# Encoder with four feed-forward stages and two memory-attention mixing layers

A Trainium2 kernel in raw Bass, and a series of changes to it. Each change is traced through the code, then its result is given.

The kernel walks through `STAGES`, four feed-forward stages with key, memory, `z` and output projections between them, and keeps the running activations in `h`. SyncE streams weights into the three `w_raw` slots, ScalarE copies them to a rounded `w_hi`, and VectorE subtracts to get `w_lo`. TensorE transposes activations into PSUM banks, ScalarE and VectorE split them into `tr_hi` and `tr_lo`, and `three` sums three products for each pair of operands. Order between engines comes only from counted semaphores such as `x_landed`, `turned`, `scaled`, `split_hi`, `split_lo` and `h_ready`. The opening of the first stage has its own path, in which the first quarter of `x` is handled two chunks at a time through `first_turned`, `first_scaled`, `first_x_hi` and `first_x_lo`.

## The inputs

The reference program's inputs, by name, type and shape:

~~~text
x: float32 [1, 256, 1024]
mem: float32 [1, 256, 1024]
positions: int32 [1, 256]
ffn1_norm: float32 [2, 1024]
ffn1_w_gate_up: float32 [2, 1024, 5632]
ffn1_w_down: float32 [2, 2816, 1024]
mix_norm: float32 [2, 1024]
w_in: float32 [2, 1024, 1024]
w_out: float32 [2, 1024, 1024]
pool_w: float32 [1, 4, 192, 192]
pool_scale: float32 [1, 768]
attn_q_norm: float32 [1, 64]
attn_sinks: float32 [1, 12]
kv_norm: float32 [1024]
w_kv: float32 [1024, 512]
k_norm: float32 [64]
mem_norm: float32 [2, 1024]
w_mem_kv: float32 [2, 1024, 512]
mem_q_norm: float32 [2, 64]
mem_k_norm: float32 [2, 64]
ffn2_norm: float32 [2, 1024]
ffn2_w_gate_up: float32 [2, 1024, 5632]
ffn2_w_down: float32 [2, 2816, 1024]
~~~

## The kernel

This version passes the check below. Parts that the changes do not touch are left out, as marked.

~~~python
from contextlib import ExitStack
import numpy as np
import concourse.bass as bass
from concourse import mybir
F32 = mybir.dt.float32
F32R = mybir.dt.float32r
I32 = mybir.dt.int32
ALU = mybir.AluOpType
ACT = mybir.ActivationFunctionType
AX = mybir.AxisListType
P = 128
D = 1024
S = 256
NT = S // P
KC = D // P
FF = ((8 * D // 3 + 127) // 128) * 128
FB = 256
STEPS = FF // FB
HD = 64
MIXER = 768
NHA = MIXER // HD
KVH = 4
GQA = NHA // KVH
MEMH = 4
GROUPS = 4
GW = MIXER // GROUPS
GC = GW // 2
WINDOWS = (2, 4, 8, 16)
CHUNK = 64
ROT = HD // 4
RH = ROT // 2
EPS = 1e-6
NEG_INF = -1e30
SM_SCALE = HD ** -0.5
SLOTS = 3
WARM_PRODUCTS = (7, 3)
MAGIC = 1.5 * 2.0 ** 23
SUM_BANK = 0
GU_BANK = 4
TR_BANK = 6
PT_BANK = 4
O_BANK = 6
GAINED = (1, 0)
FIRST_BANKS = (SUM_BANK, TR_BANK + 1)
def two_pi_parts():
    a = np.floor(2 * np.pi * 2 ** 9) / 2 ** 9
    b = np.floor((2 * np.pi - a) * 2 ** 22) / 2 ** 22
    return float(a), float(b), float(2 * np.pi - a - b)
STAGES = [("ffn0", 0), ("mkv0", 2), ("z0", 4), ("out0", 4), ("ffn1", 0), ("kv", 2),
          ("ffn2", 0), ("mkv1", 2), ("z1", 4), ("out1", 4), ("ffn3", 0)]
def weight_slots():
    used = [0] * SLOTS
    base = 0
    units = {}
    for name, n in STAGES:
        if n == 0:
            a, b, c = (base % SLOTS, (base + 1) % SLOTS, (base + 2) % SLOTS)
            units[name, "gate"] = [(a, used[a]), (b, used[b])]
            units[name, "down"] = (c, used[c])
            units[name, "end"] = (a, used[a] + STEPS)
            units[name, 0], units[name, 1] = units[name, "gate"]
            used[a] += STEPS + 1
            used[b] += STEPS
# ... lines 64 to 72 left out
UNIT = weight_slots()
FOLLOWING = {name: after for (name, _), (after, _) in zip(STAGES, STAGES[1:] + [(None, 0)])}
GAIN_ROWS = [("ffn1_norm", 0, 2), ("mem_norm", 2, 2), ("mix_norm", 4, 2), ("ffn2_norm", 6, 2), ("kv_norm", 8, 1)]
GAINS = 9
FIRST_GAINS = 2
WEIGHT_GAIN = {"mkv0": 2, "mkv1": 3}
SPLIT_GAIN = {"H0": 0, "H45": 1, "H2": 4, "H7": 5, "H3": 6, "H8": 7, "K45": 8}
SUMS = ["H0", "M", "H2", "H3", "H45", "H7", "H8"]
TURNS = ["H0", "M", "H2", "Y0", "H3", "H45", "H7", "Y1", "H8"]
SCALES = ["H0", "H2", "H3", "K45", "H45", "H7", "H8"]
SPLITS = ["H0", "M", "H2", "Y0", "H3", "K45", "H45", "H7", "Y1", "H8"]
SPLIT_INTO = {"M": "side", "Y0": "y", "Y1": "y", "K45": "y"}
STEP_OF = {"H0": 0, "H2": 1, "H3": 2, "H45": 3, "H7": 4, "H8": 5}
HEADNORMS = ["mk0", "mq0", "k1", "mk1", "qa1", "qm1"]
HEADREADY = ["mk0", "k1", "mk1", "qa1", "qm1"]
HEADTS = [("mk0", 0, 6, 0), ("mq0", 0, 0, 1), ("k1", 0, 6, 2), ("mk1", 0, 4, 3),
          ("qa1", 0, 6, 4), ("qa1", 1, 4, 4), ("qm1", 1, 4, 5), ("qm1", 0, 6, 4)]
ROUNDS = [("mem", 0, 0, MEMH, 2 * P), ("mem", 1, 0, MEMH, 2 * P),
          ("band", 0, 0, 8, P), ("band", 1, 0, 8, P), ("band", 0, 8, 4, P), ("band", 1, 8, 4, P),
          ("mem", 0, 0, MEMH, 2 * P), ("mem", 1, 0, MEMH, 2 * P)]
LAYER_ROUNDS = [(0, 2), (2, 8)]
SMALL_LOADS = 18
SOFT = 1024
# ... lines 96 to 117 left out
def encoder_kernel(nc, a, out):
    with ExitStack() as ctx:
        def sb(name, shape, dt=F32):
            return ctx.enter_context(nc.sbuf_tensor(name, shape, dt))
        def sem(name):
            return ctx.enter_context(nc.semaphore(name))
        ps = ctx.enter_context(nc.psum_tensor("ps", [P, 8, 512], F32))
# ... lines 125 to 242 left out
        def all_used(eng, unit):
            s, c = unit
            eng.wait_ge(weights_used[s], c * 2 + 2)
        def product_done(eng, t, first_done, count, unit):
            if t == 0:
                eng.wait_ge(first_done, count)
            else:
                all_used(eng, unit)
        SUM_STAGES = ["ffn0", "out0", "ffn1", "ffn2", "out1", "ffn3"]
        SUM_BASE = [0, 3, 5, 8, 11, 13]
# ... lines 253 to 255 left out
                if (t, b) == (1, 1):
                    all_used(eng, UNIT[name, "end"])
                else:
                    eng.wait_ge(sum_done, SUM_BASE[r] + 2 * t + b + 1)
            elif t == 0:
                eng.wait_ge(sum_done, SUM_BASE[r] + b + 1)
            else:
                all_used(eng, UNIT[name, 2 * b + 1])
        def half(w, b):
            return w[:, 2 * b:2 * b + 2, :]
        def split_no(name):
            return SPLITS.index(name) + 1
        def turn_no(name):
            return TURNS.index("H45" if name == "K45" else name) + 1
        def scale_no(name, t, b):
            return SCALES.index(name) + 1 - (b == 0)
        def first_two_chunks(part):
            k = 2 * part
            return (ps[:, FIRST_BANKS[part], k * P:(k + 2) * P].rearrange("p (k t) -> p k t", k=2),
                    scaled_view(0, 0)[:, k:k + 2, :], tr_hi["main"][:, k:k + 2, 0:P], tr_lo["main"][:, k:k + 2, 0:P],
                    gain_col[:, SPLIT_GAIN["H0"] * KC + k:SPLIT_GAIN["H0"] * KC + k + 2])
        def scaled_view(t, b):
            return z[:, t, b * 512:(b + 1) * 512].rearrange("p (k t) -> p k t", k=4)
        def row_scale(name, t):
            c = SUMS.index(name) * NT + t
            return row_rs[:, c:c + 1]
        def row_scaled_no(name, t):
            return SUMS.index(name) * NT + t + 1
        def head_view(name):
            src = {"mk": mkv_sb[:, :, 0:MEMH * HD], "k": kv_sb[:, :, 0:KVH * HD],
                   "mq": z[:, :, MIXER:D], "qa": z[:, :, 0:8 * HD], "qm": z[:, :, 8 * HD:D]}[name[:-1]]
            return src.rearrange("p t (n d) -> p t n d", d=HD)
        def turn_bank(name, t, b):
            return TR_BANK + 1 if name == "M" else SUM_BANK + 2 * t + b
        def turned_view(name, t, b):
            return ps[:, turn_bank(name, t, b), :].rearrange("p (k t) -> p k t", k=4)
        def score_view(r):
            kind, t, h0, nh, width = ROUNDS[r]
            flat = ps[:, 2 * (r % 2):2 * (r % 2) + 2, :].rearrange("p b n -> p (b n)")
            return flat[:, 0:nh * width].rearrange("p (n k) -> p n k", n=nh)
        def scale_view(r):
            kind, t, h0, nh, width = ROUNDS[r]
            if r < LAYER_ROUNDS[0][1]:
                return head_rs[:, HEADNORMS.index("mq0"), t * MEMH:(t + 1) * MEMH]
            if kind == "mem":
                return head_rs[:, HEADNORMS.index("qm1"), 8 * t + 4:8 * t + 8]
            return head_rs[:, HEADNORMS.index("qa1" if h0 == 0 else "qm1"), 8 * t:8 * t + nh]
        def probs_view(r):
            kind, t, h0, nh, width = ROUNDS[r]
            return probs[:, r % 2, 0:nh * width].rearrange("p (n k) -> p n k", n=nh)
        x_dram = a["x"][0].rearrange("(t p) d -> p t d", p=P)
        block = ctx.enter_context(nc.Block())
        @block.sync
        def _(sp):
# ... lines 310 to 315 left out
            def load(unit, b, parts, turn=0):
                s, c = unit
                if not isinstance(turn, int) or c + turn > 0:
                    sp.wait_ge(lo_ready[s], (c + turn) * 2 + (b - 1))
                for dst, src in parts:
                    sp.dma_start(dst, src).then_inc(raw_landed[s][b], 16)
            def load_gate_up(name, i):
                for j in range(2):
                    unit = UNIT[name, "gate"][j]
                    for b in range(2):
                        k = 4 * j + 2 * b
                        load(unit, b, [(half(w_raw[unit[0]], b)[:, :, g * FB:(g + 1) * FB],
                                        w_gu[name][:, k:k + 2, g, bass.ds(i * FB, FB)]) for g in range(2)], i)
            def load_down(name, i, unit=None):
                turn = i if unit is None else 0
                unit = UNIT[name, "down"] if unit is None else unit
                for b in range(2):
                    load(unit, b, [(half(w_raw[unit[0]], b)[:, n, :],
                                    w_dn[name][:, bass.ds(i * 2 + b, 1), n * 512:(n + 1) * 512].rearrange("p c d -> p (c d)"))
                                   for n in range(2)], turn)
            def load_dense(name, m):
                w = dense[name].rearrange("(k p) n -> p k n", p=P)
                n, j = m // 2, m % 2
                for b in range(2):
                    load(UNIT[name, m], b, [(w_raw[UNIT[name, m][0]][:, kk, :],
                                             w[:, 4 * j + kk, n * 512:(n + 1) * 512]) for kk in (2 * b, 2 * b + 1)])
            def first_two(name):
                if name.startswith("ffn"):
                    load_gate_up(name, 0)
                else:
                    load_dense(name, 0)
                    load_dense(name, 1)
            def load_first(k):
                sp.dma_start(w_raw[UNIT["ffn0", k // 4][0]][:, k % 4, :].rearrange("p (j f) -> p j f", j=2),
                             w_gu["ffn0"][:, k, :, 0:FB]).then_inc(first_landed[k], 16)
            def load_x(t, b):
                sp.dma_start(h[:, t, b * 512:(b + 1) * 512],
                             x_dram[:, t, b * 512:(b + 1) * 512]).then_inc(x_landed[t][b], 16)
            load_x(0, 0)
            for k in range(4):
                load_first(k)
            load_x(0, 1)
            load_first(4)
            load_x(1, 1)
            for k in range(5, KC):
                load_first(k)
            for name, n in STAGES:
                if n == 0:
                    load_gate_up(name, 1)
                    load_down(name, 0)
                    if name == "ffn0":
                        sp.dma_start(ycat[:, :, :], a["mem"][0].rearrange("(t p) d -> p t d", p=P)).then_inc(mem_landed, 16)
                    with sp.Fori(2, STEPS) as i:
                        load_gate_up(name, i)
                        load_down(name, i - 1)
                    load_down(name, STEPS - 1, UNIT[name, "end"])
                    if FOLLOWING[name] is not None:
                        first_two(FOLLOWING[name])
                else:
                    for m in range(2, n):
                        load_dense(name, m)
                    first_two(FOLLOWING[name])
            out_dram = out[0].rearrange("(t p) d -> p t d", p=P)
            for t in range(NT):
                for b in range(2):
                    sp.wait_ge(h_ready[t][b], 6)
                    sp.dma_start(out_dram[:, t, b * 512:(b + 1) * 512],
                                 h[:, t, b * 512:(b + 1) * 512]).then_inc(out_landed, 16)
            sp.wait_ge(out_landed, 16 * 2 * NT)
        @block.gpsimd
        def _(pool):
            step = [0]
            def link(ins):
                step[0] += 1
                ins.then_inc(pool_step, 1)
                pool.wait_ge(pool_step, step[0])
            def row_roots(name):
                for t in range(NT):
                    c = SUMS.index(name) * NT + t
                    pool.wait_ge(row_summed, c + 1)
                    link(nc.gpsimd.tensor_scalar(row_ms[:, c:c + 1], row_ss[:, c:c + 1], 1.0 / D, EPS, ALU.mult, ALU.add))
                    nc.gpsimd.tensor_tensor(row_rs[:, c:c + 1], row_ms[:, c:c + 1], minus_half[:, 0:1],
                                            ALU.pow).then_inc(row_scaled, 1)
# ... lines 399 to 432 left out
            for name, first, n in GAIN_ROWS[1:]:
                src = a[name].rearrange("l (k p) -> (l k) p", p=P) if n == 2 else a[name].rearrange("(k p) -> k p", p=P)
                row = (first - FIRST_GAINS) * KC
                pool.dma_start(gain_rows[1][row:row + n * KC, :], src).then_inc(gains_landed[1], 16)
            assert len(small) == SMALL_LOADS
            for i, (dst, src) in enumerate(small):
                pool.wait_ge(gu_done, 3 + i // 2)
                pool.dma_start(dst, src).then_inc(consts_landed, 16)
            row_roots("M")
            row_roots("H2")
# ... lines 443 to 453 left out
        def _(act):
            def high(stage, unit, j, halves=(0, 1), turn=0):
                s, c = unit
                landings = 32 if s == UNIT["ffn0", "down"][0] else 0
                for b in halves:
                    act.wait_ge(raw_landed[s][b], (c + turn) * 32 + landings)
                    if not isinstance(turn, int) or c + turn > 0:
                        act.wait_ge(weights_used[s], (c + turn) * 2 + (b - 1))
                    if stage not in WEIGHT_GAIN:
                        ins = nc.scalar.copy(half(w_hi[s], b), half(w_raw[s], b))
                    else:
                        for kk in (2 * b, 2 * b + 1):
                            g = WEIGHT_GAIN[stage] * KC + 4 * j + kk
                            ins = nc.scalar.activation(w_hi[s][:, kk, :], w_raw[s][:, kk, :], ACT.Copy,
                                                       scale=gain_col[:, g:g + 1])
                    ins.then_inc(hi_ready[s], 1)
            def high_first(k):
                s, _ = UNIT["ffn0", k // 4]
                act.wait_ge(first_landed[k], 16)
                nc.scalar.copy(w_hi[s][:, k % 4, :], w_raw[s][:, k % 4, :]).then_inc(hi_ready[s] if k % 2 else first_hi, 1)
            def high_unit(name, m, halves=(0, 1)):
                high(name, UNIT[name, m], m % 2, halves)
            def row_sum(name, t):
                src = ycat if name == "M" else h
                c = SUMS.index(name) * NT + t
                if name == "M":
                    act.wait_ge(mem_landed, 16)
                elif name == "H0":
                    act.wait_ge(x_landed[t][0], 16)
                    act.wait_ge(x_landed[t][1], 16)
                else:
                    act.wait_ge(h_ready[t][0], STEP_OF[name])
                    act.wait_ge(h_ready[t][1], STEP_OF[name])
                if c > 0:
                    act.wait_ge(row_summed, c)
                nc.scalar.activation(squares, src[:, t, :], ACT.Square,
                                     accum_out=row_ss[:, c:c + 1]).then_inc(row_summed, 1)
            def split(name, t, b):
                if name in SCALES:
                    act.wait_ge(scaled[t][b], scale_no(name, t, b))
                    src = scaled_view(t, b)
                else:
                    act.wait_ge(turned[t][b], turn_no(name))
                    src = turned_view(name, t, b)
                nc.scalar.copy(tr_hi[SPLIT_INTO.get(name, "main")][:, 4 * b:4 * b + 4, t * P:(t + 1) * P],
                               src).then_inc(split_hi[t][b], 1)
            def silu(f, c, t, norm):
                s, used = UNIT[f"ffn{f}", "gate"][1]
                if t == 0:
                    act.wait_ge(gu_done, f * STEPS + c + 1)
                else:
                    act.wait_ge(weights_used[s], (used + c) * 2 + 2)
                if isinstance(c, int) and c == 0:
                    act.wait_ge(row_scaled, row_scaled_no(norm, t))
                nc.scalar.activation(silu_g[:, t, :], ps[:, GU_BANK + t, 0:FB], ACT.Silu,
                                     scale=row_scale(norm, t)).then_inc(silu_ready, 1)
            def actT_high(e):
                act.wait_ge(act_turned, e + 1)
                nc.scalar.copy(actT_hi[:, :, :, :].rearrange("p c t n -> p (c t n)"),
                               ps[:, TR_BANK, :]).then_inc(actT_hi_ready, 1)
            def split_first(part):
                act.wait_ge(first_scaled, part + 1)
                nc.scalar.copy(first_two_chunks(part)[2], first_two_chunks(part)[1]).then_inc(
                    first_x_hi if part == 0 else split_hi[0][0], 1)
            def split_gained():
                t, b = GAINED
                act.wait_ge(turned[t][b], turn_no("H0"))
                for k in range(4):
                    g = SPLIT_GAIN["H0"] * KC + 4 * b + k
                    ins = nc.scalar.activation(tr_hi["main"][:, 4 * b + k, t * P:(t + 1) * P], turned_view("H0", t, b)[:, k, :],
                                               ACT.Copy, scale=gain_col[:, g:g + 1])
                ins.then_inc(split_hi[t][b], 1)
            def ffn(f, norm, after, behind=None):
                name = f"ffn{f}"
                gate = UNIT[name, "gate"]
                e0 = f * STEPS
                def step(c, first=False, mem=False):
                    if not first:
                        high(name, UNIT[name, "down"], None, turn=c - 1)
                    if first and f == 0:
                        high(name, gate[0], 0, (0,), turn=c + 1)
                    silu(f, c, 0, norm)
                    if first and f == 0:
                        high(name, gate[0], 0, (1,), turn=c + 1)
                    if not first:
                        actT_high(e0 + c - 1)
                    if mem:
                        split("M", 0, 0)
                    if not first or f > 0:
                        high(name, gate[0], 0, turn=c + 1)
                    silu(f, c, 1, norm)
                    if mem:
                        split("M", 0, 1)
                    high(name, gate[1], 1, turn=c + 1)
                    if mem:
                        act.wait_ge(gains_turned, 2)
                        nc.scalar.copy(gain_col[:, FIRST_GAINS * KC:GAINS * KC],
                                       ps[:, TR_BANK, 0:(GAINS - FIRST_GAINS) * KC]).then_inc(gains_ready, 1)
                        split("M", 1, 0)
                        split("M", 1, 1)
                        row_sum("M", 0)
                        row_sum("M", 1)
                step(0, first=True)
                step(1, mem=f == 0)
                if behind is not None:
                    behind()
                with act.Fori(2, STEPS - 1) as i:
                    step(i)
                last = STEPS - 1
                high(name, UNIT[name, "down"], None, turn=last - 1)
                silu(f, last, 0, norm)
                actT_high(e0 + last - 1)
                high(name, UNIT[name, "end"], None)
                silu(f, last, 1, norm)
                if FOLLOWING[name] is not None:
                    high_unit(FOLLOWING[name], 0)
                act.wait_ge(act_turned, e0 + last + 1)
                nc.scalar.copy(endT_hi[:, :, :, :].rearrange("p c t n -> p (c t n)"),
                               ps[:, TR_BANK + 1, :]).then_inc(actT_hi_ready, 1)
                if FOLLOWING[name] is not None:
                    high_unit(FOLLOWING[name], 1)
                    into = "K45" if after == "H45" else after
                    split(into, 0, 0)
                    row_sum(after, 0)
                    split(into, 0, 1)
                    split(into, 1, 0)
                    row_sum(after, 1)
                    split(into, 1, 1)
            def head_copy(y):
                name, part, bank, g = HEADTS[y]
                dst = {"mk0": mkT, "mk1": mkT, "k1": kT, "mq0": mqT, ("qm1", 1): mqT}.get(name if part == 0 else (name, part))
                first = 4 * part + (8 if name == "qm1" else 0)
                dst = qT[:, first:first + 4, :] if dst is None else dst[:, :, :]
                if y == 0:
                    act.wait_ge(consts_landed, 16 * SMALL_LOADS)
                    act.wait_ge(ones_ready, 3)
                act.wait_ge(head_turned, y + 1)
                nc.scalar.activation(dst.rearrange("p n t -> p (n t)"),
                                     ps[0:HD, bank:bank + 2, :].rearrange("p b n -> p (b n)"), ACT.Copy,
                                     scale=head_gain_col[:, g:g + 1]).then_inc(headT_ready, 1)
            def z_copy(l, n, t):
                norm = "H2" if l == 0 else "H7"
                product_done(act, t, z_done, l * 2 + n + 1, UNIT[f"z{l}", 2 * n + 1])
                if n == 0:
                    act.wait_ge(row_scaled, row_scaled_no(norm, t))
                nc.scalar.activation(z[:, t, n * 512:(n + 1) * 512], ps[:, SUM_BANK + 2 * t + n, :], ACT.Copy,
                                     scale=row_scale(norm, t)).then_inc(z_ready, 1)
            def table_of_exp():
                nc.scalar.activation(table_scratch[:, :], table_scratch[:, :], ACT.Exp)
            def exponentials(r):
                kind, t, h0, nh, width = ROUNDS[r]
                act.wait_ge(max_ready, r + 1)
                if r >= 2:
                    act.wait_ge(probs_turned, 2 * (r - 1))
                    act.wait_ge(o_ready, r - 1)
                if kind == "band":
                    nc.scalar.activation(sink_p[:, r % 2, 0:nh], sink_p[:, r % 2, 0:nh], ACT.Exp)
                for n in range(nh):
                    ins = nc.scalar.activation(probs_view(r)[:, n, :], score_view(r)[:, n, :], ACT.Exp,
                                               bias=neg_max[:, r % 2, n:n + 1], scale=scale_view(r)[:, n:n + 1],
                                               accum_out=den[:, r % 2, n:n + 1])
                    if n % (nh // 2) == nh // 2 - 1:
                        ins.then_inc(probs_ready, 1)
            def attention(l):
                r0, r1 = LAYER_ROUNDS[l]
                exponentials(r0)
                if l == 1:
                    head_copy(6)
                    head_copy(7)
                for r in range(r0 + 1, r1):
                    exponentials(r)
            act.dma_start(ident[:, :], a["c_ident"]).then_inc(ident_landed, 16)
            act.dma_start(gain_rows[0], a["ffn1_norm"].rearrange("l (k p) -> (l k) p", p=P)).then_inc(gains_landed[0], 16)
            act.dma_start(h[:, 1, 0:512], x_dram[:, 1, 0:512]).then_inc(x_landed[1][0], 16)
            act.wait_ge(ones_ready, 1)
            nc.scalar.activation(table_scratch[:, :], table_scratch[:, :], ACT.Silu)
            act.wait_ge(gains_turned, 1)
            nc.scalar.copy(gain_col[:, 0:FIRST_GAINS * KC], ps[:, TR_BANK, 0:FIRST_GAINS * KC]).then_inc(gains_ready, 1)
            high_first(0)
            split_first(0)
            high_first(1)
            split_gained()
            split_first(1)
            high_first(2)
            high_first(3)
            high_first(4)
            split("H0", 0, 1)
            high_first(5)
            split("H0", 1, 1)
            high_first(6)
            high_first(7)
            row_sum("H0", 0)
            row_sum("H0", 1)
            def sines():
                act.wait_ge(angle_ready, 1)
                nc.scalar.activation(rope[:, 6, :, :], rope[:, 4, :, :], ACT.Sin)
                nc.scalar.activation(rope[:, 7, :, :], rope[:, 5, :, :], ACT.Sin).then_inc(rope_ready, 1)
            def split_out(name, l, after):
                for t in range(NT):
                    for b in range(2):
                        split(f"Y{l}", t, b)
                high_unit(f"out{l}", 2)
                high_unit(f"out{l}", 3)
                high_unit(name, 0)
                split(after, 0, 0)
                split(after, 1, 0)
                high_unit(name, 1)
# ... lines 661 to 712 left out
        def _(dve):
            step_count = [0]
            def link(ins):
                step_count[0] += 1
                ins.then_inc(dve_step, 1)
                dve.wait_ge(dve_step, step_count[0])
# ... lines 719 to 732 left out
            def low_first(k):
                s, _ = UNIT["ffn0", k // 4]
                if k % 2:
                    dve.wait_ge(hi_ready[s], k % 4 // 2 + 1)
                else:
                    dve.wait_ge(first_hi, k // 2 + 1)
                nc.vector.tensor_tensor(w_lo[s][:, k % 4, :], w_raw[s][:, k % 4, :], w_hi[s][:, k % 4, :].bitcast(F32),
                                        ALU.subtract).then_inc(lo_ready[s] if k % 2 else first_lo, 1)
            def low_unit(name, m, halves=(0, 1)):
                low(name, UNIT[name, m], m % 2, halves)
            def scale(name, t, b):
                g = SPLIT_GAIN[name] * KC + 4 * b
                dve.wait_ge(turned[t][b], turn_no(name))
                if name == "H45":
                    dve.wait_ge(split_lo[t][b], split_no("K45"))
                    dve.wait_ge(split_hi[t][b], split_no("K45"))
                nc.vector.tensor_tensor(scaled_view(t, b), turned_view(name, t, b),
                                        gain_col[:, g:g + 4].unsqueeze(2).to_broadcast([P, 4, P]),
                                        ALU.mult).then_inc(scaled[t][b], 1)
            def split(name, t, b):
                dest = SPLIT_INTO.get(name, "main")
                hi = tr_hi[dest][:, 4 * b:4 * b + 4, t * P:(t + 1) * P]
                lo = tr_lo[dest][:, 4 * b:4 * b + 4, t * P:(t + 1) * P]
                dve.wait_ge(split_hi[t][b], split_no(name))
                nc.vector.tensor_tensor(lo, scaled_view(t, b) if name in SCALES else turned_view(name, t, b),
                                        hi.bitcast(F32), ALU.subtract).then_inc(split_lo[t][b], 1)
            def scale_first(part):
                src, dst, _, _, gain = first_two_chunks(part)
                if part == 0:
                    dve.wait_ge(first_turned, 1)
                else:
                    dve.wait_ge(turned[0][0], turn_no("H0"))
                nc.vector.tensor_tensor(dst, src, gain.unsqueeze(2).to_broadcast([P, 2, P]),
                                        ALU.mult).then_inc(first_scaled, 1)
            def split_first(part):
                _, src, hi, lo, _ = first_two_chunks(part)
                if part == 0:
                    dve.wait_ge(first_x_hi, 1)
                else:
                    dve.wait_ge(split_hi[0][0], split_no("H0"))
                nc.vector.tensor_tensor(lo, src, hi.bitcast(F32), ALU.subtract).then_inc(
                    first_x_lo if part == 0 else split_lo[0][0], 1)
            def split_gained():
                t, b = GAINED
                dve.wait_ge(split_hi[t][b], split_no("H0"))
                for k in range(4):
                    g = SPLIT_GAIN["H0"] * KC + 4 * b + k
                    cols = slice(t * P, (t + 1) * P)
                    ins = nc.vector.scalar_tensor_tensor(
                        out=tr_lo["main"][:, 4 * b + k, cols], in0=turned_view("H0", t, b)[:, k, :],
                        scalar=gain_col[:, g:g + 1], in1=tr_hi["main"][:, 4 * b + k, cols].bitcast(F32),
                        op0=ALU.mult, op1=ALU.subtract)
                ins.then_inc(split_lo[t][b], 1)
            def scaled_split(name, t, b):
                scale(name, t, b)
                split(name, t, b)
# ... lines 789 to 797 left out
            def actT_low(e):
                dve.wait_ge(actT_hi_ready, e + 1)
                nc.vector.tensor_tensor(actT_lo[:, :, :, :].rearrange("p c t n -> p (c t n)"), ps[:, TR_BANK, :],
                                        actT_hi[:, :, :, :].rearrange("p c t n -> p (c t n)").bitcast(F32),
                                        ALU.subtract).then_inc(actT_lo_ready, 1)
            def residual(r, weight, t, b):
                sum_of(dve, r, t, b)
                part = h[:, t, b * 512:(b + 1) * 512]
                nc.vector.scalar_tensor_tensor(out=part, in0=ps[:, SUM_BANK + 2 * t + b, :], scalar=weight, in1=part,
                                               op0=ALU.mult, op1=ALU.add).then_inc(h_ready[t][b], 1)
            def ffn(f, norm, after, behind=None):
# ... lines 809 to 811 left out
                e0 = f * STEPS
                def step(c, first=False, mem=False):
                    if not first:
                        low(name, UNIT[name, "down"], None, turn=c - 1)
# ... lines 816 to 870 left out
            def kv_copy(dst, done, ready, base, name, norm, t):
                product_done(dve, t, done, base // NT + 1, UNIT[name, 1])
                dve.wait_ge(row_scaled, row_scaled_no(norm, t))
                nc.vector.tensor_scalar(dst[:, t, :], ps[:, GU_BANK + t, :], row_scale(norm, t), None,
                                        ALU.mult).then_inc(ready, 1)
# ... lines 876 to 917 left out
                def less(turns, q):
                    link(nc.vector.scalar_tensor_tensor(out=ang, in0=turns, scalar=-q, in1=ang, op0=ALU.mult, op1=ALU.add))
# ... lines 920 to 961 left out
            def output(r):
                kind, t, h0, nh, width = ROUNDS[r]
                base = h0 * HD + (MIXER if kind == "mem" else 0)
                dve.wait_ge(o_done, r + 1)
                nc.vector.tensor_tensor(
                    ycat[:, t, base:base + nh * HD].rearrange("p (n d) -> p n d", d=HD),
                    ps[:, O_BANK + r % 2, 0:nh * HD].rearrange("p (n d) -> p n d", d=HD),
                    den[:, r % 2, 0:nh].unsqueeze(2).to_broadcast([P, nh, HD]), ALU.mult).then_inc(o_ready, 1)
# ... lines 970 to 983 left out
            def split_out(name, l, after):
                r = SUM_STAGES.index(f"out{l}")
                split(f"Y{l}", 1, 0)
                split(f"Y{l}", 1, 1)
                low_unit(f"out{l}", 2)
                residual(r, 1.0, 0, 0)
                low_unit(f"out{l}", 3)
                residual(r, 1.0, 1, 0)
                low_unit(name, 0)
                scaled_split(after, 0, 0)
                residual(r, 1.0, 0, 1)
                scaled_split(after, 1, 0)
                low_unit(name, 1, (0,))
                scaled_split(after, 0, 1)
                low_unit(name, 1, (1,))
                residual(r, 1.0, 1, 1)
                scaled_split(after, 1, 1)
            dve.wait_ge(gains_ready, 1)
            scale_first(0)
            scale_first(1)
            low_first(0)
            split_first(0)
            low_first(1)
            split_gained()
            split_first(1)
            low_first(2)
            low_first(3)
            scale("H0", 0, 1)
            low_first(4)
            split("H0", 0, 1)
            scale("H0", 1, 1)
            low_first(5)
            split("H0", 1, 1)
            low_first(6)
            low_first(7)
            ffn(0, "H0", "H2")
            low_unit("z0", 0)
            mkv0 = (mkv_sb, mkv_done, mkv_ready, 0, "mkv0", "M")
            kv_copy(*mkv0, 0)
            low_unit("z0", 1)
            kv_copy(*mkv0, 1)
            low_unit("z0", 2)
            dve.wait_ge(mkv_ready, NT)
            head_norm("mk0")
            low_unit("z0", 3)
            low_unit("out0", 0)
            low_unit("out0", 1)
            dve.wait_ge(z_ready, 2 * NT)
            head_norm("mq0")
            def pool_output(t):
                for g in range(GROUPS):
                    dve.wait_ge(pool_y_done, t + 1)
                    nc.vector.scalar_tensor_tensor(
                        out=ycat[:, t, g * GW:(g + 1) * GW],
                        in0=ps[:, GU_BANK + 2 * t + g // 2, (g % 2) * GW:(g % 2 + 1) * GW],
                        scalar=inv_count[:, t, g:g + 1], in1=pool_scale[:, g * GW:(g + 1) * GW],
                        op0=ALU.mult, op1=ALU.mult).then_inc(pool_y_ready, 1)
# ... lines 1041 to 1046 left out
            kv_copy(*kv, 0)
            scale("H45", 0, 0)
            scale("H45", 0, 1)
            split("H45", 0, 0)
            split("H45", 0, 1)
            low_unit("ffn2", 1)
            scale("H45", 1, 0)
            scale("H45", 1, 1)
            split("H45", 1, 0)
            split("H45", 1, 1)
            kv_copy(*kv, 1)
            def keys():
                dve.wait_ge(kv_ready, NT)
                nc.vector.tensor_copy(v_mixed[0:CHUNK, :], kv_sb[0:CHUNK, 1, 256:512]).then_inc(mixed_ready, 1)
                nc.vector.tensor_copy(v_mixed[CHUNK:P, :], kv_sb[CHUNK:P, 0, 256:512]).then_inc(mixed_ready, 1)
                dve.wait_ge(rope_ready, 1)
                head_norm("k1")
# ... lines 1064 to 1069 left out
            low_unit("z1", 2)
            dve.wait_ge(mkv_ready, 2 * NT)
            low_unit("z1", 3)
            head_norm("mk1")
            low_unit("out1", 0)
            dve.wait_ge(z_ready, 3 * NT)
            head_norm("qa1")
            low_unit("out1", 1)
            dve.wait_ge(z_ready, 4 * NT)
            head_norm("qm1")
            attention(1)
            split_out("ffn3", 1, "H8")
            ffn(3, "H8", None)
        @block.tensor
        def _(pe):
            def turn(name, src, t, b):
                for k in range(4):
                    c = (4 * b + k) * P
                    bank = FIRST_BANKS[k // 2] if (name, t, b) == ("H0", 0, 0) else turn_bank(name, t, b)
                    mm = pe.transpose(ps[:, bank, k * P:(k + 1) * P], src[:, t, c:c + P], ident[:, :])
                    if (name, t, b, k) == ("H0", 0, 0, 1):
                        mm.then_inc(first_turned, 1)
                mm.then_inc(turned[t][b], 1)
            def turn_h(name, t, b):
                if name == "H0":
                    pe.wait_ge(x_landed[t][b], 16)
                else:
                    pe.wait_ge(h_ready[t][b], STEP_OF[name])
                turn(name, h, t, b)
            def turn_mem(t, b):
                if (t, b) == (0, 0):
                    pe.wait_ge(mem_landed, 16)
                else:
                    last = 2 * t + b - 1
                    pe.wait_ge(split_lo[last // 2][last % 2], split_no("M"))
                turn("M", ycat, t, b)
            def first_piece(k, t):
                s, _ = UNIT["ffn0", k // 4]
                kk = k % 4
                if (k, t) == (0, 0):
# ... lines 1110 to 1117 left out
                mm = three(ps[:, GU_BANK + t, :], tr_hi["main"][:, k, t * P:(t + 1) * P], tr_lo["main"][:, k, t * P:(t + 1) * P],
                           w_hi[s][:, kk, :], w_lo[s][:, kk, :], k == 0, k == KC - 1)
                if t == 1 and kk % 2 == 1:
                    mm.then_inc(weights_used[s], 1)
                if t == 0 and k == KC - 1:
                    mm.then_inc(gu_done, 1)
            def first_step():
# ... lines 1125 to 1137 left out
            def three(dst, x_hi, x_lo, wh, wl, start, stop):
                pe.matmul(dst, x_hi, wh, start=start, stop=False)
                pe.matmul(dst, x_hi, wl, start=False, stop=False)
                return pe.matmul(dst, x_lo, wh, start=False, stop=stop)
            def product(units, turn, t, dst, src, split_name, wait_src, hook=None):
                for k in range(KC):
                    s, c = units[k // 4]
                    kk = k % 4
                    if hook is not None:
                        hook(k)
                    if wait_src and kk == 0:
                        pe.wait_ge(split_lo[t][k // 4], split_no(split_name))
                    if t == 0 and kk % 2 == 0:
# ... lines 1151 to 1155 left out
                return mm
            def projection(name, src, split_name, bank, done, n, t, hook=None):
                units = (UNIT[name, 2 * n], UNIT[name, 2 * n + 1])
                mm = product(units, 0, t, ps[:, bank(t, n), :], src, split_name, n == 0 or name.startswith("out"), hook)
                if t == 0:
                    mm.then_inc(done, 1)
            def late_tile(name):
                def hook(k):
                    if k == 2:
                        turn_h(name, 1, 0)
                    elif k == 4:
                        turn_h(name, 1, 1)
                return hook
            def ffn(f, norm, after, first_hook=None):
                name = f"ffn{f}"
                gate = UNIT[name, "gate"]
                c0 = f * STEPS
                def gate_up(c, t, first=False, hook=None):
                    if not first or f > 0:
                        pe.wait_ge(act_ready, (c0 + c) * 2 + (t - 1))
                    mm = product(gate, c, t, ps[:, GU_BANK + t, :], "main", norm, first, hook)
                    if t == 0:
                        mm.then_inc(gu_done, 1)
                def turn_act(c, bank):
                    pe.wait_ge(act_ready, (c0 + c) * 2 + 2)
                    for fc in range(2):
# ... lines 1182 to 1184 left out
                    mm.then_inc(act_turned, 1)
                def down(c, fc, first=False):
                    s, used = UNIT[name, "down"]
                    if fc == 0:
# ... lines 1189 to 1230 left out
                if f == 0:
                    turn_mem(1, 0)
                    pe.wait_ge(gains_landed[1], 16 * (len(GAIN_ROWS) - 1))
                    pe.transpose(ps[:, TR_BANK, 0:(GAINS - FIRST_GAINS) * KC], gain_rows[1],
                                 ident[0:(GAINS - FIRST_GAINS) * KC, 0:(GAINS - FIRST_GAINS) * KC]).then_inc(gains_turned, 1)
                down(0, 1)
                if f == 0:
# ... lines 1238 to 1367 left out
            def to_gu(t, n):
                return GU_BANK + t
            def to_sum(t, n):
                return SUM_BANK + 2 * t + n
            def out_projection(l, after):
                out = (f"out{l}", "y", f"Y{l}", to_sum, sum_done)
                def first_bank(k):
                    if k == 2:
                        turn_h(after, 0, 0)
                def second_bank(k):
                    if k == 1:
                        turn_h(after, 1, 0)
                    elif k == 3:
                        turn_h(after, 0, 1)
# ... lines 1382 to 1385 left out
            def end_tile(name):
                def hook(k):
                    if k == 4:
                        turn_h(name, 1, 1)
                return hook
            pe.wait_ge(warm_ready, 1)
            def keep_warm(n):
                for _ in range(n):
                    pe.matmul(ps[:, GU_BANK, :], warm[:, 0:P], warm[:, :], start=True, stop=True)
# ... lines 1395 to 1397 left out
            pe.transpose(ps[:, TR_BANK, 0:FIRST_GAINS * KC], gain_rows[0],
                         ident[0:FIRST_GAINS * KC, 0:FIRST_GAINS * KC]).then_inc(gains_turned, 1)
            turn_h("H0", 0, 0)
            keep_warm(WARM_PRODUCTS[1])
# ... lines 1402 to 1459 left out
_INS = ['x', 'mem', 'positions', 'ffn1_norm', 'ffn1_w_gate_up', 'ffn1_w_down', 'mix_norm', 'w_in', 'w_out',
        'pool_w', 'pool_scale', 'attn_q_norm', 'attn_sinks', 'kv_norm', 'w_kv', 'k_norm',
        'mem_norm', 'w_mem_kv', 'mem_q_norm', 'mem_k_norm', 'ffn2_norm', 'ffn2_w_gate_up', 'ffn2_w_down']
def kernel(**inputs):
# ... lines 1464 to 1469 left out
    for name, value in [(n, inputs[n]) for n in _INS] + list(shape_constants().items()):
        v = _np.ascontiguousarray(value)
        arrays[f"in_{name}_dram"] = v
        aps[name] = nc.dram_tensor(f"in_{name}_dram", v.shape, _mybir.dt.from_np(v.dtype), kind="ExternalInput").ap()
    out = nc.dram_tensor("out_0_dram", (1, S, D), _mybir.dt.float32, kind="ExternalOutput").ap()
# ... lines 1475 to 1478 left out
~~~

## The check

Each version is built for the chip and then run in the instruction-level simulator with its race detector on. The run must end, and the outputs must be finite and agree with the reference within bounds. A version can fail by a data race (a PSUM bank conflict among them), a semaphore race, a deadlock, NaN or inf, wrong values, a read of memory that it has not written, or a refusal by the build. The simulator fills memory that was never written with NaN and refuses most reads of bytes that still belong to an earlier tile.

## Change 1, to the kernel above

~~~diff
--- before.py
+++ after.py
@@ -271,7 +271,7 @@
             return SCALES.index(name) + 1 - (b == 0)
         def first_two_chunks(part):
             k = 2 * part
-            return (ps[:, FIRST_BANKS[part], k * P:(k + 2) * P].rearrange("p (k t) -> p k t", k=2),
+            return (ps[:, turn_bank("H0", 0, 0), k * P:(k + 2) * P].rearrange("p (k t) -> p k t", k=2),
                     scaled_view(0, 0)[:, k:k + 2, :], tr_hi["main"][:, k:k + 2, 0:P], tr_lo["main"][:, k:k + 2, 0:P],
                     gain_col[:, SPLIT_GAIN["H0"] * KC + k:SPLIT_GAIN["H0"] * KC + k + 2])
         def scaled_view(t, b):
@@ -348,16 +348,8 @@
             def load_first(k):
                 sp.dma_start(w_raw[UNIT["ffn0", k // 4][0]][:, k % 4, :].rearrange("p (j f) -> p j f", j=2),
                              w_gu["ffn0"][:, k, :, 0:FB]).then_inc(first_landed[k], 16)
-            def load_x(t, b):
-                sp.dma_start(h[:, t, b * 512:(b + 1) * 512],
-                             x_dram[:, t, b * 512:(b + 1) * 512]).then_inc(x_landed[t][b], 16)
-            load_x(0, 0)
-            for k in range(4):
-                load_first(k)
-            load_x(0, 1)
-            load_first(4)
-            load_x(1, 1)
-            for k in range(5, KC):
+            sp.dma_start(h[:, 0, 0:512], x_dram[:, 0, 0:512]).then_inc(x_landed[0][0], 16)
+            for k in range(KC):
                 load_first(k)
             for name, n in STAGES:
                 if n == 0:
@@ -624,7 +616,9 @@
                     exponentials(r)
             act.dma_start(ident[:, :], a["c_ident"]).then_inc(ident_landed, 16)
             act.dma_start(gain_rows[0], a["ffn1_norm"].rearrange("l (k p) -> (l k) p", p=P)).then_inc(gains_landed[0], 16)
-            act.dma_start(h[:, 1, 0:512], x_dram[:, 1, 0:512]).then_inc(x_landed[1][0], 16)
+            for t, b in ((1, 0), (0, 1), (1, 1)):
+                act.dma_start(h[:, t, b * 512:(b + 1) * 512],
+                              x_dram[:, t, b * 512:(b + 1) * 512]).then_inc(x_landed[t][b], 16)
             act.wait_ge(ones_ready, 1)
             nc.scalar.activation(table_scratch[:, :], table_scratch[:, :], ACT.Silu)
             act.wait_ge(gains_turned, 1)
~~~

The change makes `first_two_chunks` take both parts from `turn_bank("H0", 0, 0)` and issues the `x` loads for (1, 0), (0, 1) and (1, 1) from ScalarE's queue. Two things are to be checked: whether `turn` writes chunks 2 and 3 of `H0` to the bank that `first_two_chunks(1)` reads, and whether each `x_landed[t][b]` receives exactly one increment of 16 for its part of `h`.

`turn` picks `bank = FIRST_BANKS[k // 2]` for `("H0", 0, 0)`, and `FIRST_BANKS = (SUM_BANK, TR_BANK + 1)` is (0, 7). Chunks 0 and 1 go to bank 0, columns 0 to 255. Chunks 2 and 3 go to bank 7, columns 256 to 511. The edited `first_two_chunks` takes `turn_bank("H0", 0, 0)`, which is `SUM_BANK + 2 * t + b` = 0, for both parts. Part 1 therefore names bank 0, columns 256 to 511, and misses what `turn` wrote.

For the loads, SyncE signals `x_landed[0][0]`, and ScalarE's loop signals (1, 0), (0, 1) and (1, 1). Each entry gets one 16 for its own 512 columns of `h`, so this place holds.

After its wait on `gains_ready`, VectorE runs `scale_first(0)` and then `scale_first(1)`. The wait in `scale_first(1)`, `dve.wait_ge(turned[0][0], turn_no("H0"))`, asks for 1 and is met by chunk 3's transpose into bank 7. The sums that `residual` later reads from bank 0 depend on the splits this step feeds, so they are written later. The step reads columns 256 to 511 of bank 0 before they have been written.

Verdict: it reads memory that it has not written, or goes out of bounds.

Result: the version read memory that it had not written, or went out of bounds.

~~~text
RuntimeError: Attempt to read data for psum tensor ps (id: 1) accessed memory that's uninitialized
~~~

## Change 2, to the kernel above

~~~diff
--- before.py
+++ after.py
@@ -34,14 +34,13 @@
 SM_SCALE = HD ** -0.5
 SLOTS = 3
 WARM_PRODUCTS = (7, 3)
+GAINED = (1, 0)
 MAGIC = 1.5 * 2.0 ** 23
 SUM_BANK = 0
 GU_BANK = 4
 TR_BANK = 6
 PT_BANK = 4
 O_BANK = 6
-GAINED = (1, 0)
-FIRST_BANKS = (SUM_BANK, TR_BANK + 1)
 def two_pi_parts():
     a = np.floor(2 * np.pi * 2 ** 9) / 2 ** 9
     b = np.floor((2 * np.pi - a) * 2 ** 22) / 2 ** 22
@@ -271,7 +270,7 @@
             return SCALES.index(name) + 1 - (b == 0)
         def first_two_chunks(part):
             k = 2 * part
-            return (ps[:, FIRST_BANKS[part], k * P:(k + 2) * P].rearrange("p (k t) -> p k t", k=2),
+            return (ps[:, turn_bank("H0", 0, 0), k * P:(k + 2) * P].rearrange("p (k t) -> p k t", k=2),
                     scaled_view(0, 0)[:, k:k + 2, :], tr_hi["main"][:, k:k + 2, 0:P], tr_lo["main"][:, k:k + 2, 0:P],
                     gain_col[:, SPLIT_GAIN["H0"] * KC + k:SPLIT_GAIN["H0"] * KC + k + 2])
         def scaled_view(t, b):
@@ -348,16 +347,8 @@
             def load_first(k):
                 sp.dma_start(w_raw[UNIT["ffn0", k // 4][0]][:, k % 4, :].rearrange("p (j f) -> p j f", j=2),
                              w_gu["ffn0"][:, k, :, 0:FB]).then_inc(first_landed[k], 16)
-            def load_x(t, b):
-                sp.dma_start(h[:, t, b * 512:(b + 1) * 512],
-                             x_dram[:, t, b * 512:(b + 1) * 512]).then_inc(x_landed[t][b], 16)
-            load_x(0, 0)
-            for k in range(4):
-                load_first(k)
-            load_x(0, 1)
-            load_first(4)
-            load_x(1, 1)
-            for k in range(5, KC):
+            sp.dma_start(h[:, 0, 0:512], x_dram[:, 0, 0:512]).then_inc(x_landed[0][0], 16)
+            for k in range(KC):
                 load_first(k)
             for name, n in STAGES:
                 if n == 0:
@@ -624,7 +615,9 @@
                     exponentials(r)
             act.dma_start(ident[:, :], a["c_ident"]).then_inc(ident_landed, 16)
             act.dma_start(gain_rows[0], a["ffn1_norm"].rearrange("l (k p) -> (l k) p", p=P)).then_inc(gains_landed[0], 16)
-            act.dma_start(h[:, 1, 0:512], x_dram[:, 1, 0:512]).then_inc(x_landed[1][0], 16)
+            for t, b in ((1, 0), (0, 1), (1, 1)):
+                act.dma_start(h[:, t, b * 512:(b + 1) * 512],
+                              x_dram[:, t, b * 512:(b + 1) * 512]).then_inc(x_landed[t][b], 16)
             act.wait_ge(ones_ready, 1)
             nc.scalar.activation(table_scratch[:, :], table_scratch[:, :], ACT.Silu)
             act.wait_ge(gains_turned, 1)
@@ -1085,8 +1078,7 @@
             def turn(name, src, t, b):
                 for k in range(4):
                     c = (4 * b + k) * P
-                    bank = FIRST_BANKS[k // 2] if (name, t, b) == ("H0", 0, 0) else turn_bank(name, t, b)
-                    mm = pe.transpose(ps[:, bank, k * P:(k + 1) * P], src[:, t, c:c + P], ident[:, :])
+                    mm = pe.transpose(ps[:, turn_bank(name, t, b), k * P:(k + 1) * P], src[:, t, c:c + P], ident[:, :])
                     if (name, t, b, k) == ("H0", 0, 0, 1):
                         mm.then_inc(first_turned, 1)
                 mm.then_inc(turned[t][b], 1)
~~~

The change drops `FIRST_BANKS`, places all four `H0` (0, 0) chunks in `turn_bank("H0", 0, 0)`, and issues three `x` loads from ScalarE's queue. Two things are to be checked: whether `turn` and `first_two_chunks` name the same bank and columns for every chunk, and whether `scale_first(0)` reads that bank only when TensorE is not writing it.

`turn` writes chunk k to `ps[:, turn_bank(name, t, b), k * P:(k + 1) * P]`, and `first_two_chunks` reads `turn_bank("H0", 0, 0)` at columns `k * P:(k + 2) * P` with `k = 2 * part`. The bank is 0 in both. Part 0 covers columns 0 to 255 and part 1 covers 256 to 511, so all four chunks are named alike and this place holds.

TensorE issues the transposes for k = 0 to 3. `first_turned` is incremented by k = 1, and `turned[0][0]` by k = 3. `scale_first(0)` waits only for `first_turned` at 1, so VectorE knows that chunks 0 and 1 are done and nothing about k = 2 and k = 3. Those two write columns 256 to 511 of the same bank 0 across all 128 partitions, and `turn` has no wait between them and VectorE's read.

The Trainium skill's PSUM page states that two engines on one bank and quadrant collide even at disjoint columns, without arbitration. VectorE's read of bank 0 therefore races TensorE's write.

Verdict: it fails with a data race.

Result: the version failed with a data race.

~~~text
PsumBankConflict: PSUM bank conflict (core 0): DVE READ(ps) and the earlier PE WRITE(ps) both use PSUM bank 0, partitions 0-31, and nothing orders them: the earlier instruction is PE instruction #12 and engine DVE is only synchronized with PE instructions through #10. Two engines may not access one 2048-byte PSUM bank within the same 32-partition quadrant at the same time, reads included and whether or not their bytes overlap (here partitions 0-127 on PE and 0-127 on DVE): the bank is one single-ported RAM per partition and the hardware does not arbitrate. On trn2 the NEFF runs to completion and NRT reports TRAINIUM_NC_ERROR_TYPE_PSUM_COLLISION (NRT_EXEC_COMPLETED_WITH_ERR, code 1004), a colliding read can return corrupted data and a colliding Activation or DVE write is mostly dropped; measured for every pairing of a PE write, an Activation read or write and a DVE read or write in one block, clean across quadrants and across banks. Order the two with a semaphore wait, or put them on different banks. (neuron-cc's scheduler fences such pairs, in a pass concourse does not run; Tile serializes the accesses to each PSUM bank.)
[cut]
~~~

## Change 3, to the kernel above

~~~diff
--- before.py
+++ after.py
@@ -348,16 +348,8 @@
             def load_first(k):
                 sp.dma_start(w_raw[UNIT["ffn0", k // 4][0]][:, k % 4, :].rearrange("p (j f) -> p j f", j=2),
                              w_gu["ffn0"][:, k, :, 0:FB]).then_inc(first_landed[k], 16)
-            def load_x(t, b):
-                sp.dma_start(h[:, t, b * 512:(b + 1) * 512],
-                             x_dram[:, t, b * 512:(b + 1) * 512]).then_inc(x_landed[t][b], 16)
-            load_x(0, 0)
-            for k in range(4):
-                load_first(k)
-            load_x(0, 1)
-            load_first(4)
-            load_x(1, 1)
-            for k in range(5, KC):
+            sp.dma_start(h[:, 0, 0:512], x_dram[:, 0, 0:512]).then_inc(x_landed[0][0], 16)
+            for k in range(KC):
                 load_first(k)
             for name, n in STAGES:
                 if n == 0:
@@ -624,7 +616,9 @@
                     exponentials(r)
             act.dma_start(ident[:, :], a["c_ident"]).then_inc(ident_landed, 16)
             act.dma_start(gain_rows[0], a["ffn1_norm"].rearrange("l (k p) -> (l k) p", p=P)).then_inc(gains_landed[0], 16)
-            act.dma_start(h[:, 1, 0:512], x_dram[:, 1, 0:512]).then_inc(x_landed[1][0], 16)
+            for t, b in ((1, 0), (0, 1), (1, 1)):
+                act.dma_start(h[:, t, b * 512:(b + 1) * 512],
+                              x_dram[:, t, b * 512:(b + 1) * 512]).then_inc(x_landed[t][b], 16)
             act.wait_ge(ones_ready, 1)
             nc.scalar.activation(table_scratch[:, :], table_scratch[:, :], ACT.Silu)
             act.wait_ge(gains_turned, 1)
~~~

The change issues the `x` loads for (1, 0), (0, 1) and (1, 1) from ScalarE's queue and leaves SyncE the (0, 0) load followed by all `load_first` calls. Two things are to be checked: whether every quarter of `h` is loaded once and signalled on its own `x_landed[t][b]`, and whether every reader of `h` waits on the `x_landed` entries for the quarters it reads.

SyncE now issues one load of `h[:, 0, 0:512]` with 16 on `x_landed[0][0]`. ScalarE's loop over `((1, 0), (0, 1), (1, 1))` issues the other three, each with 16 on its own `x_landed[t][b]`; `load_x` and ScalarE's single old load are gone. Four quarters have four loads and four separate counts of 16. The Trainium skill's DMA page says completion is not FIFO per issuing engine, and with separate semaphores no wait relies on it.

`turn_h("H0", t, b)` waits for `x_landed[t][b]` at 16, and `turn` reads columns from `(4 * b + k) * P`, all inside that quarter. `row_sum("H0", t)` reads the whole of `h[:, t, :]` and waits for both `x_landed[t][0]` and `x_landed[t][1]`.

`residual` updates `h` on VectorE. By then VectorE has waited for `turned[0][0]`, `turned[0][1]` and `turned[1][1]` directly, and for `turned[1][0]` through ScalarE's `split_hi[1][0]`. Each of these follows its own `x_landed`, so every reader is ordered behind its loads.

Verdict: it passes the check.

Result: the version passed the check.

## Change 4, to the kernel above

~~~diff
--- before.py
+++ after.py
@@ -357,14 +357,14 @@
             load_x(0, 1)
             load_first(4)
             load_x(1, 1)
-            for k in range(5, KC):
-                load_first(k)
+            load_first(5)
+            load_first(6)
+            load_first(7)
+            sp.dma_start(ycat[:, :, :], a["mem"][0].rearrange("(t p) d -> p t d", p=P)).then_inc(mem_landed, 16)
             for name, n in STAGES:
                 if n == 0:
                     load_gate_up(name, 1)
                     load_down(name, 0)
-                    if name == "ffn0":
-                        sp.dma_start(ycat[:, :, :], a["mem"][0].rearrange("(t p) d -> p t d", p=P)).then_inc(mem_landed, 16)
                     with sp.Fori(2, STEPS) as i:
                         load_gate_up(name, i)
                         load_down(name, i - 1)
~~~

The change moves the load of `mem` into `ycat` ahead of the `STAGES` loop, directly after `load_first(7)`, and writes the last three `load_first` calls out singly. Two things are to be checked: whether no other access to `ycat` can overlap the load at its earlier place, and whether `mem_landed` still receives exactly the 16 that `turn_mem` and `row_sum` wait for.

At its new place the `ycat` load moves ahead of `load_gate_up(name, 1)` and `load_down(name, 0)` of "ffn0", which write `w_raw`; the first of them waits on `lo_ready`. The engines' openings that can now overlap it use other buffers: ScalarE's `row_sum("H0", t)` takes `h` because `src = ycat if name == "M" else h`, `turn_h` reads `h`, and VectorE's `scale` and `split` steps use `z`, `ps`, `tr_hi` and `tr_lo`. The first readers of `ycat` are `turn_mem(0, 0)` and `row_sum("M", t)`, and both wait for `mem_landed`. Each later `turn_mem` waits for the `split_lo` of the quarter before it, a chain that starts at (0, 0). VectorE's writes to `ycat`, in `pool_output` and `output`, come after `kv_copy(*mkv0, 1)`, whose wait on `row_scaled` follows `row_sum("M", 1)`. No access overlaps the load.

`STAGES` holds "ffn0" once, so the removed line ran once, and the moved line runs once outside the loop. `mem_landed` receives one 16, which is what `pe.wait_ge(mem_landed, 16)` and `act.wait_ge(mem_landed, 16)` ask for. `KC` is 8, so `range(5, KC)` was 5, 6 and 7, the three calls written out. The load has no wait ahead of it that could block.

Verdict: it passes the check.

Result: the version passed the check.
